# A change to a kernel

A Trainium2 kernel in Tile. Each change is traced through the code before it is run; then its result is given, and at the end why.

## The inputs

From the reference program:

~~~python
D_MODEL = 1024
BATCH = 1
SEQ = 2048
DEPTH = 1
D_MIX = D_MODEL
S5_WIDTH = D_MIX // 4
S5_GROUP = 16
S5_GROUPS = S5_WIDTH // S5_GROUP
S5_STATE = 64
S5_MIN_DECAY = 1e-4
GLA_WIDTH = D_MIX // 2
GLA_HEADS = 4
GLA_DV = GLA_WIDTH // GLA_HEADS
GLA_DK = GLA_DV // 2
GLA_KEY_WIDTH = GLA_HEADS * GLA_DK
GLA_GATE_RANK = 16
GLA_TAU = 16.0
GLA_CHUNK = 64
LRU_WIDTH = D_MIX - S5_WIDTH - GLA_WIDTH
LRU_BLOCKS = 8
LRU_BLOCK = LRU_WIDTH // LRU_BLOCKS
LRU_CONV = 4
LRU_C = 8.0
D_FF = 4 * D_MODEL
DEEPNORM_ALPHA = (2 * DEPTH) ** 0.25
DEEPNORM_BETA = (8 * DEPTH) ** -0.25
LN_EPS = 1e-5
RMS_EPS = 1e-6
SPLIT_SIZES = (S5_WIDTH, GLA_KEY_WIDTH, GLA_KEY_WIDTH, GLA_WIDTH, GLA_WIDTH,
               GLA_GATE_RANK, LRU_WIDTH, LRU_WIDTH)
D_IN = sum(SPLIT_SIZES)
kernel_name = 'hymba_style_s5_gla_rglru_deepnorm'
_first_inputs = setup_inputs
_narrow_inputs = setup_inputs
~~~

The reference program's inputs, by name, type and shape:

~~~text
x: float32 [1, 2048, 1024]
ln_in_g: float32 [1024]
ln_in_b: float32 [1024]
w_in: float32 [1, 1024, 2320]
s5_lambda_re: float32 [1, 16, 64]
s5_lambda_im: float32 [1, 16, 64]
s5_log_dt: float32 [1, 16]
s5_b_re: float32 [1, 16, 64, 16]
s5_b_im: float32 [1, 16, 64, 16]
s5_c_re: float32 [1, 16, 16, 64]
s5_c_im: float32 [1, 16, 16, 64]
s5_d: float32 [1, 256]
s5_w_glu: float32 [1, 256, 256]
gla_w_gate_up: float32 [1, 16, 256]
gla_b_gate: float32 [1, 256]
gla_norm_g: float32 [1, 128]
lru_conv_w: float32 [1, 4, 256]
lru_conv_b: float32 [1, 256]
lru_w_r: float32 [1, 8, 32, 32]
lru_b_r: float32 [1, 256]
lru_w_i: float32 [1, 8, 32, 32]
lru_b_i: float32 [1, 256]
lru_lambda: float32 [1, 256]
w_out: float32 [1, 1024, 1024]
ln1_g: float32 [1, 1024]
ln1_b: float32 [1, 1024]
mlp_w1: float32 [1, 1024, 4096]
mlp_w2: float32 [1, 4096, 1024]
ln2_g: float32 [1, 1024]
ln2_b: float32 [1, 1024]
~~~

## The kernel

This version passes the check below. Parts that the changes do not touch are left out, as marked.

~~~python
import math
from contextlib import ExitStack
import concourse.bass as bass
import concourse.tile as tile
from concourse import mybir
from concourse.masks import make_identity
from concourse._compat import with_exitstack
F32 = mybir.dt.float32
F32R = mybir.dt.float32r
I32 = mybir.dt.int32
AF = mybir.ActivationFunctionType
ALU = mybir.AluOpType
P = 128
SEQ = 2048
D = 1024
KD = D // P
DFF = 4096
ALPHA = 2.0 ** 0.25
LN_EPS = 1e-5
RMS_EPS = 1e-6
TAU_INV = 1.0 / 16.0
BLK = 512
NBLK = SEQ // BLK
C_U, C_Q, C_K, C_V, C_R, C_GZ, C_LX, C_LG = 0, 256, 512, 768, 1280, 1792, 1808, 2064
NCH = SEQ // 8
# ... lines 26 to 33 left out
):
    nc = tc.nc
    V, S, G, T = nc.vector, nc.scalar, nc.gpsimd, nc.tensor
    PSUM = bass.MemoryType.PSUM
# ... lines 38 to 40 left out
    w1_v = mlp_w1[0].rearrange("(k p) f -> p k f", p=P)
    def load(dst, src):
        nc.sync.dma_start(dst, src)
    def store(dst, src):
        nc.sync.dma_start(dst, src)
    def gload(dst, src):
        nc.gpsimd.dma_start(dst, src)
    gstore = gload
    const = ctx.enter_context(tc.tile_pool(name="const", bufs=1))
    dram = ctx.enter_context(tc.tile_pool(name="dram", bufs=1, space=bass.MemoryType.DRAM))
    actp = ctx.enter_context(tc.tile_pool(name="actp", bufs=1))
    wp = ctx.enter_context(tc.tile_pool(name="wp", bufs=4))
    rowp = ctx.enter_context(tc.tile_pool(name="rowp", bufs=2))
    wst = ctx.enter_context(tc.tile_pool(name="wst", bufs=2))
    gbp = ctx.enter_context(tc.tile_pool(name="gbp", bufs=2))
    smallp = ctx.enter_context(tc.tile_pool(name="smallp", bufs=4))
    ps_mm = ctx.enter_context(tc.tile_pool(name="ps_mm", bufs=4, space=PSUM))
    ps_tp = ctx.enter_context(tc.tile_pool(name="ps_tp", bufs=2, space=PSUM))
    ps_sm = ctx.enter_context(tc.tile_pool(name="ps_sm", bufs=2, space=PSUM))
    h_d = dram.tile([SEQ, D], F32, name="h_d")
    h1_d = dram.tile([SEQ, D], F32, name="h1_d")
    mix_d = dram.tile([KD, P, SEQ], F32, name="mix_d")
    u_d = dram.tile([SEQ, 256], F32, name="u_d")
    y_d = dram.tile([SEQ, 256], F32, name="y_d")
    s5w_d = dram.tile([P, 16, 5, P], F32, name="s5w_d")
    tab_d = dram.tile([P, 16, 2, NCH + 1], F32, name="tab_d")
    ident = const.tile([P, P], F32, name="ident")
    make_identity(nc, ident)
    cst = const.tile([P, 8], F32, name="cst")
# ... lines 70 to 72 left out
    act = actp.tile([P, 2, KD, 2, BLK], F32R, name="act")
    def f(ap):
        return ap.bitcast(F32)
    def split(pair, src):
        S.activation(pair[:, 0], src, AF.Copy)
        V.tensor_tensor(pair[:, 1], src, f(pair[:, 0]), op=ALU.subtract)
    def ln_gb(g_ap, b_ap, nm):
        g_t = gbp.tile([P, D], F32, tag="gb", name=f"g_{nm}")
        b_t = gbp.tile([P, D], F32, tag="gb", name=f"b_{nm}")
        load(g_t, g_ap.partition_broadcast(P))
        load(b_t, b_ap.partition_broadcast(P))
        return g_t, b_t
    def ln_row(r, gb, nm):
        st = smallp.tile([P, 2, 6], F32, tag="lnst", name=f"st_{nm}")
        for c in range(2):
            V.bn_stats(st[:, c, :], r[:, c * 512:(c + 1) * 512])
        mv = smallp.tile([P, 2], F32, tag="lnmv", name=f"mv_{nm}")
        V.bn_aggr(mv, st)
        rs = smallp.tile([P, 2], F32, tag="lnrs", name=f"rs_{nm}")
        V.tensor_scalar(rs[:, 0:1], mv[:, 1:2], LN_EPS, None, op0=ALU.add)
        G.tensor_tensor(rs[:, 1:2], rs[:, 0:1], mhalf_c, op=ALU.pow)
        V.scalar_tensor_tensor(r, r, mv[:, 0:1], gb[0], op0=ALU.subtract, op1=ALU.mult)
        V.scalar_tensor_tensor(r, r, rs[:, 1:2], gb[1], op0=ALU.mult, op1=ALU.add)
    def rows_to_act(r, half, t, nm):
        for kh in range(2):
            tp = ps_tp.tile([P, 4, P], F32, tag="tp", name=f"tp_{nm}_{kh}")
            for j in range(4):
                k = 4 * kh + j
                T.transpose(tp[:, j, :], r[:, k * P:(k + 1) * P], ident)
            hi = act[:, half, 4 * kh:4 * kh + 4, 0, t * P:(t + 1) * P]
            lo = act[:, half, 4 * kh:4 * kh + 4, 1, t * P:(t + 1) * P]
            S.activation(hi, tp, AF.Copy)
            V.tensor_tensor(lo, tp, f(hi), op=ALU.subtract)
    def col2(ap, nm):
        t = const.tile([P, 2], F32, name=nm)
        load(t, ap.rearrange("(c p) -> p c", p=P))
        return t
    gb_in = ln_gb(ln_in_g, ln_in_b, "in")
    def ln_in_rows(b):
        res = []
        for t in range(4):
            tok = b * BLK + t * P
            r = rowp.tile([P, D], F32, tag="row", name=f"xr_{b}_{t}")
            load(r, xf[tok:tok + P, :])
            ln_row(r, gb_in, f"in{b}_{t}")
            store(h_d[tok:tok + P, :], r)
            res.append(r)
        return res
    def unit(shape, srcs, nm):
        st = wst.tile([P] + shape, F32, tag="wst", name=f"st_{nm}")
        for ix, src in srcs:
            load(st[ix], src)
        pr = wp.tile([P, 2] + shape, F32R, tag="w", name=f"w_{nm}")
        split(pr, st)
        return pr
    ALL = slice(None)
    def unit_in(c0, w, k0=0, nk=KD, nm="w", c1=None, w1n=0):
        srcs = [((ALL, ALL, slice(0, w)), w_in_v[:, k0:k0 + nk, c0:c0 + w])]
        if w1n:
            srcs.append(((ALL, ALL, slice(w, w + w1n)), w_in_v[:, k0:k0 + nk, c1:c1 + w1n]))
        return unit([nk, w + w1n], srcs, nm)
    def lru_params():
        pr = {}
        pr["cb"] = col2(lru_conv_b[0], "lcb")
        pr["br"] = col2(lru_b_r[0], "lbr")
        pr["bi"] = col2(lru_b_i[0], "lbi")
        cw = const.tile([P, 2, 4], F32, name="lcw")
        for ct in range(2):
            for j in range(4):
                gload(cw[:, ct, j:j + 1], lru_conv_w[0][j, ct * P:(ct + 1) * P].rearrange("(p o) -> p o", o=1))
        pr["cw"] = cw
        bd = const.tile([P, 2, 2, P], F32, name="lbd")
        V.memset(bd, 0.0)
        for wi, w in enumerate((lru_w_r, lru_w_i)):
            for blk in range(8):
                ct, q = divmod(blk, 4)
                gload(bd[32 * q:32 * q + 32, ct, wi, 32 * q:32 * q + 32], w[0][blk])
        pr["bd"] = bd
        lam = col2(lru_lambda[0], "llam")
        e = const.tile([P, 2], F32, name="lru_e")
        w_ = const.tile([P, 8], F32, name="lru_w")
        V.tensor_scalar(w_[:, 0:2], lam, -1.0, None, op0=ALU.mult)
        V.tensor_tensor(w_[:, 2:4], lam, w_[:, 0:2], op=ALU.min)
        exp_acc(e, w_[:, 2:4], const, "lru", (P, 2))
        V.tensor_scalar(w_[:, 4:6], e, 2.0, None, op0=ALU.add)
        V.reciprocal(w_[:, 4:6], w_[:, 4:6])
        V.tensor_tensor(w_[:, 4:6], w_[:, 4:6], e, op=ALU.mult)
        z = w_[:, 4:6]
        V.tensor_tensor(w_[:, 6:8], z, z, op=ALU.mult)
        z2 = w_[:, 6:8]
        q_ = const.tile([P, 2], F32, name="lru_q")
        cf = [2.0 / (2 * i + 1) for i in range(8)]
        V.tensor_scalar(q_, z2, cf[7], None, op0=ALU.mult)
        for i in range(6, 0, -1):
            V.scalar_tensor_tensor(q_, q_, cf[i], z2, op0=ALU.add, op1=ALU.mult)
        V.scalar_tensor_tensor(q_, q_, cf[0], z, op0=ALU.add, op1=ALU.mult)
        c4 = const.tile([P, 2], F32, name="lru_c4")
        V.tensor_scalar(w_[:, 0:2], w_[:, 0:2], 0.0, None, op0=ALU.max)
        V.tensor_tensor(c4, q_, w_[:, 0:2], op=ALU.add)
        V.tensor_scalar(c4, c4, 4.0, None, op0=ALU.mult)
        pr["c4"] = c4
        c8n = const.tile([P, 2], F32, name="lru_c8n")
        V.tensor_scalar(c8n, c4, -2.0, None, op0=ALU.mult)
        pr["c8n"] = c8n
        carry = const.tile([P, 2], F32, name="lru_carry")
        V.memset(carry, 0.0)
        pr["carry"] = carry
        return pr
    MAGIC = 12582912.0
    def exp_acc(dst, src, pool, nm, shape):
        a = [pool.tile(list(shape), F32, name=f"ea{i}_{nm}") for i in range(4)]
        ni = pool.tile(list(shape), I32, name=f"eai_{nm}")
        xc, n, r, p = a
        V.tensor_scalar(xc, src, -88.0, 88.3, op0=ALU.max, op1=ALU.min)
        V.tensor_scalar(n, xc, 1.0 / math.log(2.0), MAGIC, op0=ALU.mult, op1=ALU.add)
        V.tensor_scalar(n, n, MAGIC, None, op0=ALU.subtract)
        V.scalar_tensor_tensor(r, n, -0.693359375, xc, op0=ALU.mult, op1=ALU.add)
        V.scalar_tensor_tensor(r, n, 2.12194440e-4, r, op0=ALU.mult, op1=ALU.add)
        V.tensor_scalar(p, r, 1.0 / 5040.0, None, op0=ALU.mult)
        for c in (1.0 / 720.0, 1.0 / 120.0, 1.0 / 24.0, 1.0 / 6.0, 0.5, 1.0):
            V.scalar_tensor_tensor(p, p, c, r, op0=ALU.add, op1=ALU.mult)
        V.tensor_scalar(ni, n, 127.0, 8388608.0, op0=ALU.add, op1=ALU.mult)
        V.tensor_scalar(p, p, 1.0, None, op0=ALU.add)
        V.tensor_tensor(dst, p, ni.bitcast(F32), op=ALU.mult)
    def gla_params():
        pr = {}
        bg = const.tile([P, 2], F32, name="gbg")
        gload(bg, gla_b_gate[0].rearrange("(c p) -> p c", p=P))
        pr["bg"] = bg
        ng = const.tile([P, 1], F32, name="gng")
        gload(ng, gla_norm_g[0].rearrange("(p o) -> p o", o=1))
        pr["ng"] = ng
        wgu = const.tile([16, 256], F32, name="wgu")
        gload(wgu, gla_w_gate_up[0])
        pr["wgu"] = wgu
        cm = const.tile([P, 4, 64], F32, name="cmask")
        V.memset(cm, 1.0)
        V.memset(cm[:, :, 0:1], 0.0)
        pr["cm"] = cm
        mk = const.tile([P, 1, 1, 64], I32, name="mk")
        mf = const.tile([P, 64], F32, name="mf")
        V.memset(mf, 1.0)
        for q in range(2):
            G.affine_select(mf[64 * q:64 * q + 64, :], mf[64 * q:64 * q + 64, :], pattern=[[1, 64]],
                            compare_op=ALU.is_ge, fill=0.0, base=0, channel_multiplier=-1)
        V.tensor_copy(mk[:, 0, 0, :], mf)
        pr["mk"] = mk
        lz = const.tile([P, 4, 2, 64], F32, name="lz")
        scb = const.tile([P, 2, 2, P], F32, name="scb")
        kz = const.tile([P, 2, 2, P], F32, name="kz")
        G.memset(lz, 0.0)
        G.memset(scb, 0.0)
        G.memset(kz, 0.0)
        pr["lz"], pr["scb"], pr["kz"] = lz, scb, kz
        return pr
    s5 = {}
    s5["rho"] = const.tile([P, 16], F32, name="s5rho")
    s5["carry"] = const.tile([P, 16], F32, name="s5carry")
    s5["apr"] = const.tile([P, 16, 9], F32, name="s5apr")
    s5["api"] = const.tile([P, 16, 9], F32, name="s5api")
    s5["bb1"] = None
    def dup_load(dst, src_pg):
        gload(dst[0:64], src_pg)
        gload(dst[64:128], src_pg)
    def s5_setup1(pool):
        def t16(nm):
            return pool.tile([P, 16], F32, name=f"s5_{nm}")
        def TT(o_, a, b, op):
            V.tensor_tensor(o_, a, b, op=op)
        lr, li, dtb, dt = t16("lr"), t16("li"), t16("dtb"), t16("dt")
        dup_load(lr, s5_lambda_re[0].rearrange("g p -> p g"))
        dup_load(li, s5_lambda_im[0].rearrange("g p -> p g"))
        gload(dtb, s5_log_dt[0].partition_broadcast(P))
        exp_acc(dt, dtb, pool, "dt", (P, 16))
        V.tensor_scalar(lr, lr, -1e-4, None, op0=ALU.min)
        lrdt, th, mag = t16("lrdt"), t16("th"), t16("mag")
# ... lines 249 to 267 left out
        ni = pool.tile([P, 16], I32, name="s5_ni")
        b0 = pool.tile([P, 16], I32, name="s5_b0")
        b1 = pool.tile([P, 16], I32, name="s5_b1")
# ... lines 271 to 324 left out
        b_1 = pool.tile([P, 16, 16], F32, name="s5_b1t")
        b_2 = pool.tile([P, 16, 16], F32, name="s5_b2t")
        tb = pool.tile([P, 16, 16], F32, name="s5_tb")
        br_v = s5_b_re[0].rearrange("g p c -> p g c")
        bi_v = s5_b_im[0].rearrange("g p c -> p g c")
        gload(b_1[0:64], br_v)
        gload(b_1[64:128], bi_v)
        gload(b_2[0:64], bi_v)
        gload(b_2[64:128], br_v)
        frb = fr.unsqueeze(2).to_broadcast([P, 16, 16])
        fib = fi.unsqueeze(2).to_broadcast([P, 16, 16])
        bb1, bb2 = s5["bb1"], s5["bb2"]
# ... lines 337 to 343 left out
        c1p, c2p = s5["c1p"], s5["c2p"]
        for hf in range(2):
            for o_, (a, b) in ((c1p, (s5_c_re, s5_c_im)), (c2p, (s5_c_im, s5_c_re))):
                ct_ = pool.tile([P, P], F32, tag="s5_cst", name="s5_cst")
                gload(ct_[:, 0:64], a[0][8 * hf:8 * hf + 8].rearrange("g c p -> (g c) p"))
                gload(ct_[:, 64:128], b[0][8 * hf:8 * hf + 8].rearrange("g c p -> (g c) p"))
                tp = ps_tp.tile([P, P], F32, tag="tp", name="s5_ctp")
# ... lines 351 to 354 left out
        lb = pool.tile([P, 16, 2, 17], F32, name="s5_lb")
        la = pool.tile([P, 16, 2, 17], F32, name="s5_la")
        wp_ = pool.tile([P, 16, 2, 8], F32, name="s5_wp")
        wq_ = pool.tile([P, 16, 2, 8], F32, name="s5_wq")
        def square(oc, os, ic, is_):
            TT(t1, ic, ic, ALU.mult)
            TT(t2, is_, is_, ALU.mult)
            TT(z, ic, is_, ALU.mult)
            TT(oc, t1, t2, ALU.subtract)
            V.tensor_scalar(os, z, 2.0, None, op0=ALU.mult)
        for _ in range(3):
# ... lines 366 to 385 left out
        for g in range(16):
            tb4 = pool.tile([P, 2, NCH + 1], F32, tag="s5_tab", name="s5_tab")
            p_ = pool.tile([P, 16, 16], F32, tag="s5_p", name="s5_p")
            q_ = pool.tile([P, 16, 16], F32, tag="s5_q", name="s5_q")
# ... lines 390 to 402 left out
            V.tensor_copy(tb4[:, 0, NCH:NCH + 1], la[:, g, 0, 16:17])
            V.tensor_scalar(tb4[:, 1, NCH:NCH + 1], la[:, g, 1, 16:17], -1.0, None, op0=ALU.mult)
            gstore(tab_d[:, g], tb4)
            if g % 2 == 1:
                yield
    def s5_setup2(pool):
        def TT(o_, a, b, op):
            V.tensor_tensor(o_, a, b, op=op)
        bb1, bb2, c1p, c2p = s5["bb1"], s5["bb2"], s5["c1p"], s5["c2p"]
        apr, api = s5["apr"], s5["api"]
        dsk = pool.tile([16, 16], F32, name="s5_dsk")
        gload(dsk, s5_d[0].rearrange("(g c) -> c g", c=16))
        aps = pool.tile([P, 16, 9], F32, name="s5_aps")
        V.tensor_copy(aps, api)
        V.tensor_scalar(aps[0:64], aps[0:64], -1.0, None, op0=ALU.mult)
        for bt in range(8):
            gs = slice(2 * bt, 2 * bt + 2)
            w5 = pool.tile([P, 2, 5, P], F32, tag="s5_w5", name="s5_w5", bufs=1)
            xa = pool.tile([P, 2, 8, 16], F32, tag="s5_xa", name="s5_xa")
            xb = pool.tile([P, 2, 9, 16], F32, tag="s5_xb", name="s5_xb")
            o1 = pool.tile([P, 2, 9, 16], F32, tag="s5_o1", name="s5_o1")
# ... lines 424 to 433 left out
            xr = pool.tile([P, 2, 8, 16], F32, tag="s5_xr", name="s5_xr")
            for d in range(8):
                V.tensor_copy(xr[:, :, 7 - d, :], xa[:, :, d, :])
            tp = ps_tp.tile([P, 2, P], F32, tag="tp", name="s5_xtp")
# ... lines 438 to 457 left out
            tps = ps_sm.tile([16, 2, P], F32, tag="sm", name="s5_tps")
# ... lines 459 to 462 left out
            tf = pool.tile([16, 2, P], F32, tag="s5_tf", name="s5_tf")
# ... lines 464 to 469 left out
            for i in range(8):
                gload(w5[16 * i:16 * i + 16, :, 2, 16 * i:P], tf[:, :, 0:P - 16 * i])
            gstore(s5w_d[:, gs], w5)
            yield
    gla = {}
    lru = {}
    def lru_unit(b, ct, xl, lg):
        pr = lru["p"]
        for s in range(2):
            o = 256 * s
            nm = f"{b}_{ct}_{s}"
            xc = lru["pool"].tile([P, 256], F32, tag="l_xc", name=f"xc_{nm}")
            V.tensor_scalar(xc, xl[:, o + 3:o + 259], pr["cw"][:, ct, 3:4], pr["cb"][:, ct:ct + 1],
                            op0=ALU.mult, op1=ALU.add)
            for j in range(3):
                V.scalar_tensor_tensor(xc, xl[:, o + j:o + j + 256], pr["cw"][:, ct, j:j + 1], xc,
                                       op0=ALU.mult, op1=ALU.add)
            ps = ps_sm.tile([P, 2, 256], F32, tag="sm", name=f"lps_{nm}")
            for wi in range(2):
                T.matmul(ps[:, wi, :], pr["bd"][:, ct, wi, :], xc, start=True, stop=True)
            rt = lru["pool"].tile([P, 256], F32, tag="l_r", name=f"lr_{nm}")
            gi = lru["pool"].tile([P, 256], F32, tag="l_gi", name=f"lgi_{nm}")
            pt = lru["pool"].tile([P, 256], F32, tag="l_p", name=f"lp_{nm}")
            S.activation(rt, ps[:, 0, :], AF.Sigmoid, bias=pr["br"][:, ct:ct + 1])
            S.activation(gi, ps[:, 1, :], AF.Sigmoid, bias=pr["bi"][:, ct:ct + 1])
            S.activation(pt, rt, AF.Exp, scale=pr["c8n"][:, ct:ct + 1])
            S.activation(rt, rt, AF.Tanh, scale=pr["c4"][:, ct:ct + 1])
            V.tensor_tensor(xc, xc, gi, op=ALU.mult)
            S.activation(gi, rt, AF.Sqrt)
            V.scalar_tensor_tensor(rt, pt, 1.0, rt, op0=ALU.add, op1=ALU.mult)
            V.scalar_tensor_tensor(xc, pt, 1.0, xc, op0=ALU.add, op1=ALU.mult)
            V.tensor_scalar(rt, rt, -1.0, 1.0, op0=ALU.mult, op1=ALU.add)
            V.tensor_tensor(xc, xc, gi, op=ALU.mult)
            V.tensor_tensor_scan(gi, rt, xc, pr["carry"][:, ct:ct + 1], op0=ALU.mult, op1=ALU.add)
            V.tensor_copy(pr["carry"][:, ct:ct + 1], gi[:, 255:256])
            V.tensor_tensor(gi, gi, lg[:, o:o + 256], op=ALU.mult)
            tok = b * BLK + o
            gstore(mix_d[6 + ct][:, tok:tok + 256], gi)
    def gla_unit(b, hp, s, q, k, v, gzT, sr, st):
# ... lines 509 to 511 left out
        nm = f"{b}_{hp}_{s}"
        pg = ps_sm.tile([P, 256], F32, tag="sm", name=f"pg_{nm}")
        T.matmul(pg, pr["wgu"][:, hp * P:hp * P + P], gzT[0:16, o:o + 256], start=True, stop=True)
        a_ = pool.tile([P, 256], F32, tag="g_a", name=f"ga_{nm}")
        b_ = pool.tile([P, 256], F32, tag="g_b", name=f"gb_{nm}")
        c_ = pool.tile([P, 256], F32, tag="g_c", name=f"gc_{nm}")
        d_ = pool.tile([P, 256], F32, tag="g_d", name=f"gd_{nm}")
        bg = pr["bg"][:, hp:hp + 1]
        S.activation(c_, pg, AF.Abs, bias=bg)
        V.tensor_scalar(b_, pg, bg, 0.0, op0=ALU.add, op1=ALU.min)
# ... lines 522 to 524 left out
        V.tensor_tensor_scan(a_, pr["cm"].rearrange("p c i -> p (c i)"), b_, 0.0, op0=ALU.mult, op1=ALU.add)
# ... lines 526 to 531 left out
        dec = smallp.tile([P, 4], F32, tag="g_dec", name=f"dec_{nm}")
# ... lines 533 to 540 left out
        ps = ps_sm.tile([P, 2, 2, 64], F32, tag="sm", name=f"gps_{nm}")
# ... lines 542 to 544 left out
        kt = ps_tp.tile([P, 2, P], F32, tag="tp", name=f"kt_{nm}")
# ... lines 546 to 554 left out
        up = ps_sm.tile([P, 4, P], F32, tag="sm", name=f"up_{nm}")
# ... lines 556 to 561 left out
        for c in range(4):
            states.append(st)
            ns = pool.tile([P, P], F32, tag=f"g_s", name=f"gs_{nm}_{c}", bufs=6)
# ... lines 565 to 569 left out
        ov = ps_sm.tile([P, 2, 2, P], F32, tag="sm", name=f"ov_{nm}")
# ... lines 571 to 579 left out
        ss = smallp.tile([P, 4], F32, tag="g_ss", name=f"ss_{nm}")
        on = pool.tile([P, 2, 2, P], F32, tag="g_on", name=f"on_{nm}")
# ... lines 582 to 588 left out
        ot = ps_tp.tile([P, 2, 2, P], F32, tag="tp", name=f"ot_{nm}")
# ... lines 590 to 592 left out
        mo = pool.tile([P, 2, 256], F32, tag="g_mo", name=f"mo_{nm}")
        tok = b * BLK + o
        for h in range(2):
            V.scalar_tensor_tensor(mo[:, h, :], ot[:, h].rearrange("p t i -> p (t i)"), pr["ng"],
                                   sr[h][:, o:o + 256], op0=ALU.mult, op1=ALU.mult)
            gstore(mix_d[2 + 2 * hp + h][:, tok:tok + 256], mo[:, h, :])
        return st
    def s5_batch(sb, bt):
        pool = s5["pool"]
        nm = f"{sb}_{bt}"
        t0 = sb * 1024
        k0 = sb * P
        w5 = pool.tile([P, 2, 5, P], F32, tag="s_w5", name=f"w5_{nm}")
        gload(w5, s5w_d[:, 2 * bt:2 * bt + 2])
        tb = pool.tile([P, 2, 2, P + 1], F32, tag="s_tab", name=f"tab_{nm}")
        gload(tb, tab_d[:, 2 * bt:2 * bt + 2, :, k0:k0 + P + 1])
        uk = pool.tile([P, 8, 32], F32, tag="s_u", name=f"uk_{nm}", bufs=2)
        gload(uk, u_d[t0:t0 + 1024, 32 * bt:32 * bt + 32].rearrange("(k j) c -> k j c", j=8))
        ug = pool.tile([P, 2, 8, 16], F32, tag="s_ug", name=f"ug_{nm}")
        S.activation(ug.rearrange("k g j c -> k j g c"), uk.rearrange("k j (g c) -> k j g c", c=16), AF.Copy)
        tp = ps_tp.tile([P, 2, P], F32, tag="tp", name=f"utp_{nm}")
        for j in range(2):
            T.transpose(tp[:, j, :], ug[:, j].rearrange("k j c -> k (j c)"), ident)
        uT = pool.tile([P, 2, P], F32, tag="s_uT", name=f"uT_{nm}")
        S.activation(uT, tp, AF.Copy)
        ps = ps_sm.tile([P, 2, 2, P], F32, tag="sm", name=f"sw_{nm}")
        for w in range(2):
            for j in range(2):
                T.matmul(ps[:, w, j, :], w5[:, j, w, :], uT[:, j, :], start=True, stop=True)
        m1 = pool.tile([P, 2, P], F32, tag="s_m1", name=f"m1_{nm}")
        m2 = pool.tile([P, 2, P], F32, tag="s_m2", name=f"m2_{nm}")
        gt = pool.tile([P, 2, P + 1], F32, tag="s_g", name=f"gt_{nm}")
        V.tensor_tensor(m1, ps[:, 0], tb[:, :, 0, 1:P + 1], op=ALU.mult)
        V.tensor_tensor(m2, ps[:, 1], tb[:, :, 1, 1:P + 1], op=ALU.mult)
        V.tensor_tensor(m1, m1, m2, op=ALU.add)
        cr = s5["carry"][:, 2 * bt:2 * bt + 2]
        V.tensor_copy(gt[:, :, 0], cr)
        for j in range(2):
            g = 2 * bt + j
            V.tensor_tensor_scan(gt[:, j, 1:P + 1], s5["rho"][:, g:g + 1].to_broadcast([P, P]), m1[:, j, :],
                                 s5["carry"][:, g:g + 1], op0=ALU.mult, op1=ALU.add)
        V.tensor_copy(cr, gt[:, :, P])
        V.tensor_tensor(m1, gt[:, :, 0:P], tb[:, :, 0, 0:P], op=ALU.mult)
        V.tensor_tensor(m2, gt[:, :, 0:P], tb[:, :, 1, 0:P], op=ALU.mult)
        py = ps_sm.tile([P, 2, P], F32, tag="sm", name=f"py_{nm}")
        for j in range(2):
            T.matmul(py[:, j, :], uT[:, j, :], w5[:, j, 2, :], start=True, stop=False)
            T.matmul(py[:, j, :], m1[:, j, :], w5[:, j, 3, :], start=False, stop=False)
            T.matmul(py[:, j, :], m2[:, j, :], w5[:, j, 4, :], start=False, stop=True)
        yk = pool.tile([P, 8, 2, 16], F32, tag="s_yk", name=f"yk_{nm}")
        S.activation(yk.rearrange("k j g c -> k g j c"), py.rearrange("k g (j c) -> k g j c", c=16),
                     AF.Gelu_apprx_tanh)
        gstore(y_d[t0:t0 + 1024, 32 * bt:32 * bt + 32].rearrange("(k j) c -> k j c", j=8),
              yk.rearrange("k j g c -> k j (g c)"))
    def s5_glu(sb):
        pool = s5["pool"]
        for q in range(4):
            tok = sb * 1024 + 256 * q
            nm = f"{sb}_{q}"
            tp = ps_tp.tile([P, 2, 256], F32, tag="tp", name=f"ytp_{nm}")
            for t in range(2):
                yr = pool.tile([P, 256], F32, tag="s_yr", name=f"yr_{nm}")
                gload(yr, y_d[tok + t * P:tok + t * P + P, :])
                for hf in range(2):
                    T.transpose(tp[:, hf, t * P:t * P + P], yr[:, hf * P:hf * P + P], ident)
            yT = pool.tile([P, 2, 256], F32, tag="s_yT", name=f"yT_{nm}")
            S.activation(yT, tp, AF.Copy)
            ps = ps_sm.tile([P, 2, 256], F32, tag="sm", name=f"glu_{nm}")
            for ct in range(2):
                for hf in range(2):
                    T.matmul(ps[:, ct, :], s5["wglu"][:, hf, ct * P:ct * P + P], yT[:, hf, :],
                             start=(hf == 0), stop=(hf == 1))
            sg = pool.tile([P, 2, 256], F32, tag="s_sg", name=f"sg_{nm}")
            S.activation(sg, ps, AF.Sigmoid)
            V.tensor_tensor(sg, sg, yT, op=ALU.mult)
            for ct in range(2):
                gstore(mix_d[ct][:, tok:tok + 256], sg[:, ct, :])
    def mm3(ps, lhs, rhs, first, last):
        T.matmul(ps, lhs[0], rhs[0], start=first, stop=False)
        T.matmul(ps, lhs[0], rhs[1], start=False, stop=False)
        T.matmul(ps, lhs[1], rhs[0], start=False, stop=last)
    def proj_T(units, half, nm):
        ps = ps_mm.tile([P, BLK], F32, tag="mm", name=f"pz_{nm}")
        i = 0
        for un, k0, nk in units:
            for k in range(nk):
                mm3(ps, (un[:, 0, k, :], un[:, 1, k, :]),
                    (act[:, half, k0 + k, 0, :], act[:, half, k0 + k, 1, :]), i == 0, i == KD - 1)
                i += 1
        return ps
    def proj_rows(units, half, t, n, nm):
        ps = ps_mm.tile([P, n], F32, tag="mm", name=f"pr_{nm}")
        i = 0
        tk = slice(t * P, t * P + P)
        for un, k0, nk in units:
            for k in range(nk):
                mm3(ps, (act[:, half, k0 + k, 0, tk], act[:, half, k0 + k, 1, tk]),
                    (un[:, 0, k, :], un[:, 1, k, :]), i == 0, i == KD - 1)
                i += 1
        return ps
    zpool = tc.tile_pool(name="glap", bufs=1)
    gpool = zpool.__enter__()
    lpool_cm = tc.tile_pool(name="lrup", bufs=1)
    lpool = lpool_cm.__enter__()
    gla["pool"] = gpool
    lru["pool"] = lpool
    rows = ln_in_rows(0)
    for t in range(4):
        rows_to_act(rows[t], 0, t, f"h0_{t}")
    lru["p"] = lru_params()
    gla["p"] = gla_params()
    wglu = const.tile([P, 2, 256], F32, name="wglu")
    load(wglu, s5_w_glu[0].rearrange("(h p) c -> p h c", p=P))
    s5["wglu"] = wglu
    su0_cm = tc.tile_pool(name="s5su0", bufs=1)
    su0 = su0_cm.__enter__()
    for nm in ("bb1", "bb2", "c1p", "c2p"):
        s5[nm] = su0.tile([P, 16, 16], F32, name=f"s5{nm}")
    su1_cm = tc.tile_pool(name="s5su1", bufs=1)
    su1 = s5_setup1(su1_cm.__enter__())
    bg_state = {"gen": su1, "stage": 0, "cm": su1_cm}
    def background():
        if bg_state["stage"] > 1:
            return
        try:
            next(bg_state["gen"])
        except StopIteration:
            bg_state["cm"].__exit__(None, None, None)
            bg_state["stage"] += 1
            if bg_state["stage"] == 1:
                bg_state["cm"] = tc.tile_pool(name="s5su2", bufs=1)
                bg_state["gen"] = s5_setup2(bg_state["cm"].__enter__())
            else:
                su0_cm.__exit__(None, None, None)
                bg_state["cm"] = tc.tile_pool(name="s5p", bufs=1)
                s5["pool"] = bg_state["cm"].__enter__()
# ... lines 729 to 731 left out
    def evac_lx(b, ct, ps):
        xl = lpool.tile([P, BLK + 3], F32, tag="l_x", name=f"xl_{b}_{ct}", bufs=2)
        if b == 0:
            V.memset(xl[:, 0:3], 0.0)
        else:
            V.tensor_copy(xl[:, 0:3], lru_halo[ct])
        S.activation(xl[:, 3:BLK + 3], ps, AF.Copy)
        ha = smallp.tile([P, 3], F32, tag=f"l_halo{ct}", name=f"halo_{b}_{ct}", bufs=2)
        V.tensor_copy(ha, xl[:, BLK:BLK + 3])
        lru_halo[ct] = ha
        return xl
    def group_lru(sb, ct):
        ux = unit_in(C_LX + ct * P, P, nm=f"lx{ct}_{sb}")
        ug = unit_in(C_LG + ct * P, P, nm=f"lg{ct}_{sb}")
        for half in range(2):
            b = 2 * sb + half
            xl = evac_lx(b, ct, proj_T([(ux, 0, KD)], half, f"lx{ct}_{b}"))
            pg = proj_T([(ug, 0, KD)], half, f"lg{ct}_{b}")
            lg = lpool.tile([P, BLK], F32, tag="l_g", name=f"lg_{b}_{ct}", bufs=2)
            S.activation(lg, pg, AF.Gelu_apprx_tanh)
            lru_unit(b, ct, xl, lg)
            background()
    def group_v(sb, hp):
        c0 = C_V + 256 * hp
        if hp == 0:
            units = [(unit_in(c0, 256, k0, nk, f"v0_{sb}_{k0}", C_GZ, 16), k0, nk)
                     for k0, nk in ((0, 3), (3, 3), (6, 2))]
        else:
            units = [(unit_in(c0, 256, k0, 4, f"v1_{sb}_{k0}"), k0, 4) for k0 in (0, 4)]
        for half in range(2):
            b = 2 * sb + half
            v = gpool.tile([P, 4, 256], F32, tag="g_v", name=f"v_{b}_{hp}", bufs=2)
            z["v", b, hp] = v
            if hp == 0:
                gr = gpool.tile([P, 4, 16], F32, tag="g_gr", name=f"gr_{b}")
                gzp = ps_tp.tile([16, BLK], F32, tag="tp", name=f"gzp_{b}")
            for t in range(4):
                ps = proj_rows(units, half, t, 272 if hp == 0 else 256, f"v{hp}_{b}_{t}")
                S.activation(v[:, t, :], ps[:, 0:256], AF.Copy)
                if hp == 0:
                    S.activation(gr[:, t, :], ps[:, 256:272], AF.Copy)
                    T.transpose(gzp[:, t * P:t * P + P], gr[:, t, :], ident)
            if hp == 0:
                gzT = gpool.tile([16, BLK], F32, tag="g_gz", name=f"gzT_{b}", bufs=2)
                S.activation(gzT, gzp, AF.Copy)
                z["gz", b] = gzT
            background()
    def group_qk(sb, hp):
        uq = unit_in(C_Q + hp * P, P, nm=f"q{hp}_{sb}")
        uk = unit_in(C_K + hp * P, P, nm=f"k{hp}_{sb}")
        for half in range(2):
            b = 2 * sb + half
            for nm, un, sc in (("q", uq, 0.125), ("k", uk, 1.0)):
                ps = proj_T([(un, 0, KD)], half, f"{nm}{hp}_{b}")
                t = gpool.tile([P, BLK], F32, tag=f"g_{nm}", name=f"{nm}_{b}_{hp}", bufs=2)
                S.activation(t, ps, AF.Copy, scale=sc)
                z[nm, b, hp] = t
            background()
    def group_r(sb, hp):
        us = [unit_in(C_R + (2 * hp + h) * P, P, nm=f"r{2 * hp + h}_{sb}") for h in range(2)]
        for half in range(2):
            b = 2 * sb + half
            sr = []
            for h in range(2):
                ps = proj_T([(us[h], 0, KD)], half, f"r{2 * hp + h}_{b}")
                t = gpool.tile([P, BLK], F32, tag="g_sr", name=f"sr_{b}_{hp}_{h}", bufs=3)
                S.activation(t, ps, AF.Silu)
                sr.append(t)
            for s in range(2):
                gstate[hp] = gla_unit(b, hp, s, z["q", b, hp], z["k", b, hp], z["v", b, hp], z["gz", b], sr,
                                      gstate[hp])
            background()
    def group_u(sb):
        units = [(unit_in(C_U, 256, k0, 4, f"u_{sb}_{k0}"), k0, 4) for k0 in (0, 4)]
        for half in range(2):
            b = 2 * sb + half
            for t in range(4):
                ps = proj_rows(units, half, t, 256, f"u_{b}_{t}")
                ur = smallp.tile([P, 256], F32, tag="u_row", name=f"ur_{b}_{t}", bufs=2)
                S.activation(ur, ps, AF.Copy)
                tok = b * BLK + t * P
                gstore(u_d[tok:tok + P, :], ur)
    rows1 = ln_in_rows(1)
    for t in range(4):
        rows_to_act(rows1[t], 1, t, f"h1_{t}")
    group_lru(0, 0)
    group_lru(0, 1)
    group_v(0, 0)
    group_qk(0, 0)
    group_r(0, 0)
    group_v(0, 1)
    group_qk(0, 1)
    rows2 = ln_in_rows(2)
    group_r(0, 1)
    group_u(0)
    while bg_state["stage"] < 2:
        background()
    for t in range(4):
        rows_to_act(rows2[t], 0, t, f"h2_{t}")
    rows3 = ln_in_rows(3)
    for t in range(4):
        rows_to_act(rows3[t], 1, t, f"h3_{t}")
    for bt in range(8):
        s5_batch(0, bt)
    s5_glu(0)
    group_u(1)
    for bt in range(8):
        s5_batch(1, bt)
    group_v(1, 0)
    s5_glu(1)
    group_qk(1, 0)
    group_r(1, 0)
    group_v(1, 1)
    group_qk(1, 1)
    group_r(1, 1)
    group_lru(1, 0)
    group_lru(1, 1)
    bg_state["cm"].__exit__(None, None, None)
    lpool_cm.__exit__(None, None, None)
    zpool.__exit__(None, None, None)
    rowb_cm = tc.tile_pool(name="rowb", bufs=5)
    rowb = rowb_cm.__enter__()
    gb1 = ln_gb(ln1_g[0], ln1_b[0], "ln1")
    for b in range(NBLK):
        half = b % 2
        for k in range(0, KD, 2):
            st = wst.tile([P, 2, BLK], F32, tag="wst", name=f"mx_{b}_{k}")
# ... lines 859 to 862 left out
        for t in range(4):
            r = rowb.tile([P, D], F32, tag="rowb", name=f"hr_{b}_{t}")
# ... lines 865 to 867 left out
        for dh in range(2):
            ds_ = slice(dh * 512, dh * 512 + 512)
            pss = [ps_mm.tile([P, 512], F32, tag="mm", name=f"po_{b}_{dh}_{t}") for t in range(4)]
# ... lines 871 to 886 left out
    hidp = ctx.enter_context(tc.tile_pool(name="hidp", bufs=6))
    accp = ctx.enter_context(tc.tile_pool(name="accp", bufs=8))
    gb2 = None
    FB = 256
    NFB = DFF // FB
    def load_h1T(sb):
        for half in range(2):
            for t in range(4):
                tok = (2 * sb + half) * BLK + t * P
                r = rowp.tile([P, D], F32, tag="row", name=f"h1r_{sb}_{half}_{t}")
                load(r, h1_d[tok:tok + P, :])
                rows_to_act(r, half, t, f"h1T{sb}_{half}_{t}")
    load_h1T(0)
    for sb in range(2):
        accs = []
        for t in range(8):
            a = accp.tile([P, D], F32, tag="acc", name=f"acc_{sb}_{t}")
# ... lines 904 to 908 left out
        for fb in range(NFB):
# ... lines 910 to 914 left out
            for th in range(2):
                for fi in range(2):
                    ps = ps_mm.tile([P, BLK], F32, tag="mm", name=f"ph_{sb}_{fb}_{th}_{fi}")
# ... lines 918 to 920 left out
                    hd = hidp.tile([P, 2, BLK], F32R, tag="hid", name=f"hid_{sb}_{fb}_{th}_{fi}")
                    rl = hidp.tile([P, BLK], F32, tag="rl", name=f"rl_{sb}_{fb}_{th}_{fi}", bufs=2)
# ... lines 923 to 933 left out
            for t in range(8):
                th, tt = divmod(t, 4)
                tk = slice(tt * P, tt * P + P)
                for dh in range(2):
                    ds_ = slice(dh * 512, dh * 512 + 512)
                    ps = ps_mm.tile([P, 512], F32, tag="mm", name=f"pf_{sb}_{fb}_{t}_{dh}")
# ... lines 940 to 952 left out
_INS = ['x', 'ln_in_g', 'ln_in_b', 'w_in', 's5_lambda_re', 's5_lambda_im', 's5_log_dt',
# ... lines 954 to 957 left out
_OUTS = [((1, 2048, 1024), 'float32')]
def kernel(**inputs):
# ... lines 960 to 966 left out
    for name in _INS:
        a = _np.ascontiguousarray(inputs[name])
        arrays[f"in_{name}_dram"] = a
        args.append(nc.dram_tensor(f"in_{name}_dram", a.shape, _mybir.dt.from_np(a.dtype), kind="ExternalInput").ap())
    for i, (shape, dtype) in enumerate(_OUTS):
        dt = _mybir.dt.from_np(_np.dtype(dtype))
        args.append(nc.dram_tensor(f"out_{i}_dram", shape, dt, kind="ExternalOutput").ap())
# ... lines 974 to 979 left out
~~~

## The check

Each version is built for the chip and then run in the instruction-level simulator with its race detector on. The run must end, and the outputs must be finite and agree with the reference within bounds. A version can fail by a data race, a semaphore race, a deadlock, NaN or inf, wrong values, a read of memory that it has not written, or a refusal by the build. The simulator fills memory that was never written with NaN and refuses most reads of bytes that still belong to an earlier tile. Tile gives a tile its slot at its first write; tiles of one tag take their slots in the order in which the code first writes them, while other ready work may be reordered; a deadlock over slots is found when the kernel is built.

## Change 1, to the kernel above

~~~diff
--- before.py
+++ after.py
@@ -108,16 +108,14 @@
         load(t, ap.rearrange("(c p) -> p c", p=P))
         return t
     gb_in = ln_gb(ln_in_g, ln_in_b, "in")
-    def ln_in_rows(b):
-        res = []
+    def fill_act(b):
         for t in range(4):
             tok = b * BLK + t * P
             r = rowp.tile([P, D], F32, tag="row", name=f"xr_{b}_{t}")
             load(r, xf[tok:tok + P, :])
             ln_row(r, gb_in, f"in{b}_{t}")
             store(h_d[tok:tok + P, :], r)
-            res.append(r)
-        return res
+            rows_to_act(r, b % 2, t, f"h{b}_{t}")
     def unit(shape, srcs, nm):
         st = wst.tile([P] + shape, F32, tag="wst", name=f"st_{nm}")
         for ix, src in srcs:
@@ -139,14 +137,14 @@
         cw = const.tile([P, 2, 4], F32, name="lcw")
         for ct in range(2):
             for j in range(4):
-                gload(cw[:, ct, j:j + 1], lru_conv_w[0][j, ct * P:(ct + 1) * P].rearrange("(p o) -> p o", o=1))
+                load(cw[:, ct, j:j + 1], lru_conv_w[0][j, ct * P:(ct + 1) * P].rearrange("(p o) -> p o", o=1))
         pr["cw"] = cw
         bd = const.tile([P, 2, 2, P], F32, name="lbd")
         V.memset(bd, 0.0)
         for wi, w in enumerate((lru_w_r, lru_w_i)):
             for blk in range(8):
                 ct, q = divmod(blk, 4)
-                gload(bd[32 * q:32 * q + 32, ct, wi, 32 * q:32 * q + 32], w[0][blk])
+                load(bd[32 * q:32 * q + 32, ct, wi, 32 * q:32 * q + 32], w[0][blk])
         pr["bd"] = bd
         lam = col2(lru_lambda[0], "llam")
         e = const.tile([P, 2], F32, name="lru_e")
@@ -197,13 +195,13 @@
     def gla_params():
         pr = {}
         bg = const.tile([P, 2], F32, name="gbg")
-        gload(bg, gla_b_gate[0].rearrange("(c p) -> p c", p=P))
+        load(bg, gla_b_gate[0].rearrange("(c p) -> p c", p=P))
         pr["bg"] = bg
         ng = const.tile([P, 1], F32, name="gng")
-        gload(ng, gla_norm_g[0].rearrange("(p o) -> p o", o=1))
+        load(ng, gla_norm_g[0].rearrange("(p o) -> p o", o=1))
         pr["ng"] = ng
         wgu = const.tile([16, 256], F32, name="wgu")
-        gload(wgu, gla_w_gate_up[0])
+        load(wgu, gla_w_gate_up[0])
         pr["wgu"] = wgu
         cm = const.tile([P, 4, 64], F32, name="cmask")
         V.memset(cm, 1.0)
@@ -232,8 +230,8 @@
     s5["api"] = const.tile([P, 16, 9], F32, name="s5api")
     s5["bb1"] = None
     def dup_load(dst, src_pg):
-        gload(dst[0:64], src_pg)
-        gload(dst[64:128], src_pg)
+        load(dst[0:64], src_pg)
+        load(dst[64:128], src_pg)
     def s5_setup1(pool):
         def t16(nm):
             return pool.tile([P, 16], F32, name=f"s5_{nm}")
@@ -242,7 +240,7 @@
         lr, li, dtb, dt = t16("lr"), t16("li"), t16("dtb"), t16("dt")
         dup_load(lr, s5_lambda_re[0].rearrange("g p -> p g"))
         dup_load(li, s5_lambda_im[0].rearrange("g p -> p g"))
-        gload(dtb, s5_log_dt[0].partition_broadcast(P))
+        load(dtb, s5_log_dt[0].partition_broadcast(P))
         exp_acc(dt, dtb, pool, "dt", (P, 16))
         V.tensor_scalar(lr, lr, -1e-4, None, op0=ALU.min)
         lrdt, th, mag = t16("lrdt"), t16("th"), t16("mag")
@@ -327,10 +325,10 @@
         tb = pool.tile([P, 16, 16], F32, name="s5_tb")
         br_v = s5_b_re[0].rearrange("g p c -> p g c")
         bi_v = s5_b_im[0].rearrange("g p c -> p g c")
-        gload(b_1[0:64], br_v)
-        gload(b_1[64:128], bi_v)
-        gload(b_2[0:64], bi_v)
-        gload(b_2[64:128], br_v)
+        load(b_1[0:64], br_v)
+        load(b_1[64:128], bi_v)
+        load(b_2[0:64], bi_v)
+        load(b_2[64:128], br_v)
         frb = fr.unsqueeze(2).to_broadcast([P, 16, 16])
         fib = fi.unsqueeze(2).to_broadcast([P, 16, 16])
         bb1, bb2 = s5["bb1"], s5["bb2"]
@@ -345,8 +343,8 @@
         for hf in range(2):
             for o_, (a, b) in ((c1p, (s5_c_re, s5_c_im)), (c2p, (s5_c_im, s5_c_re))):
                 ct_ = pool.tile([P, P], F32, tag="s5_cst", name="s5_cst")
-                gload(ct_[:, 0:64], a[0][8 * hf:8 * hf + 8].rearrange("g c p -> (g c) p"))
-                gload(ct_[:, 64:128], b[0][8 * hf:8 * hf + 8].rearrange("g c p -> (g c) p"))
+                load(ct_[:, 0:64], a[0][8 * hf:8 * hf + 8].rearrange("g c p -> (g c) p"))
+                load(ct_[:, 64:128], b[0][8 * hf:8 * hf + 8].rearrange("g c p -> (g c) p"))
                 tp = ps_tp.tile([P, P], F32, tag="tp", name="s5_ctp")
                 T.transpose(tp, ct_, ident)
                 V.tensor_copy(o_[:, 8 * hf:8 * hf + 8, :].rearrange("p g c -> p (g c)"), tp)
@@ -402,7 +400,7 @@
             V.scalar_tensor_tensor(os, p_, -1.0, q_, op0=ALU.mult, op1=ALU.subtract)
             V.tensor_copy(tb4[:, 0, NCH:NCH + 1], la[:, g, 0, 16:17])
             V.tensor_scalar(tb4[:, 1, NCH:NCH + 1], la[:, g, 1, 16:17], -1.0, None, op0=ALU.mult)
-            gstore(tab_d[:, g], tb4)
+            store(tab_d[:, g], tb4)
             if g % 2 == 1:
                 yield
     def s5_setup2(pool):
@@ -411,13 +409,13 @@
         bb1, bb2, c1p, c2p = s5["bb1"], s5["bb2"], s5["c1p"], s5["c2p"]
         apr, api = s5["apr"], s5["api"]
         dsk = pool.tile([16, 16], F32, name="s5_dsk")
-        gload(dsk, s5_d[0].rearrange("(g c) -> c g", c=16))
+        load(dsk, s5_d[0].rearrange("(g c) -> c g", c=16))
         aps = pool.tile([P, 16, 9], F32, name="s5_aps")
         V.tensor_copy(aps, api)
         V.tensor_scalar(aps[0:64], aps[0:64], -1.0, None, op0=ALU.mult)
         for bt in range(8):
             gs = slice(2 * bt, 2 * bt + 2)
-            w5 = pool.tile([P, 2, 5, P], F32, tag="s5_w5", name="s5_w5", bufs=1)
+            w5 = pool.tile([P, 2, 5, P], F32, tag="s5_w5", name="s5_w5", bufs=2)
             xa = pool.tile([P, 2, 8, 16], F32, tag="s5_xa", name="s5_xa")
             xb = pool.tile([P, 2, 9, 16], F32, tag="s5_xb", name="s5_xb")
             o1 = pool.tile([P, 2, 9, 16], F32, tag="s5_o1", name="s5_o1")
@@ -468,8 +466,8 @@
                                        tf[:, j, 0:16], op0=ALU.mult, op1=ALU.add)
             V.memset(w5[:, :, 2, :], 0.0)
             for i in range(8):
-                gload(w5[16 * i:16 * i + 16, :, 2, 16 * i:P], tf[:, :, 0:P - 16 * i])
-            gstore(s5w_d[:, gs], w5)
+                load(w5[16 * i:16 * i + 16, :, 2, 16 * i:P], tf[:, :, 0:P - 16 * i])
+            store(s5w_d[:, gs], w5)
             yield
     gla = {}
     lru = {}
@@ -602,9 +600,9 @@
         nm = f"{sb}_{bt}"
         t0 = sb * 1024
         k0 = sb * P
-        w5 = pool.tile([P, 2, 5, P], F32, tag="s_w5", name=f"w5_{nm}")
+        w5 = pool.tile([P, 2, 5, P], F32, tag="s_w5", name=f"w5_{nm}", bufs=2)
         gload(w5, s5w_d[:, 2 * bt:2 * bt + 2])
-        tb = pool.tile([P, 2, 2, P + 1], F32, tag="s_tab", name=f"tab_{nm}")
+        tb = pool.tile([P, 2, 2, P + 1], F32, tag="s_tab", name=f"tab_{nm}", bufs=2)
         gload(tb, tab_d[:, 2 * bt:2 * bt + 2, :, k0:k0 + P + 1])
         uk = pool.tile([P, 8, 32], F32, tag="s_u", name=f"uk_{nm}", bufs=2)
         gload(uk, u_d[t0:t0 + 1024, 32 * bt:32 * bt + 32].rearrange("(k j) c -> k j c", j=8))
@@ -644,14 +642,14 @@
                      AF.Gelu_apprx_tanh)
         gstore(y_d[t0:t0 + 1024, 32 * bt:32 * bt + 32].rearrange("(k j) c -> k j c", j=8),
               yk.rearrange("k j g c -> k j (g c)"))
-    def s5_glu(sb):
+    def s5_glu(sb, q):
         pool = s5["pool"]
-        for q in range(4):
+        if True:
             tok = sb * 1024 + 256 * q
             nm = f"{sb}_{q}"
             tp = ps_tp.tile([P, 2, 256], F32, tag="tp", name=f"ytp_{nm}")
             for t in range(2):
-                yr = pool.tile([P, 256], F32, tag="s_yr", name=f"yr_{nm}")
+                yr = pool.tile([P, 256], F32, tag="s_ug", name=f"yr_{nm}")
                 gload(yr, y_d[tok + t * P:tok + t * P + P, :])
                 for hf in range(2):
                     T.transpose(tp[:, hf, t * P:t * P + P], yr[:, hf * P:hf * P + P], ident)
@@ -696,41 +694,39 @@
     lpool = lpool_cm.__enter__()
     gla["pool"] = gpool
     lru["pool"] = lpool
-    rows = ln_in_rows(0)
-    for t in range(4):
-        rows_to_act(rows[t], 0, t, f"h0_{t}")
+    fill_act(0)
     lru["p"] = lru_params()
     gla["p"] = gla_params()
     wglu = const.tile([P, 2, 256], F32, name="wglu")
     load(wglu, s5_w_glu[0].rearrange("(h p) c -> p h c", p=P))
     s5["wglu"] = wglu
-    su0_cm = tc.tile_pool(name="s5su0", bufs=1)
-    su0 = su0_cm.__enter__()
-    for nm in ("bb1", "bb2", "c1p", "c2p"):
-        s5[nm] = su0.tile([P, 16, 16], F32, name=f"s5{nm}")
-    su1_cm = tc.tile_pool(name="s5su1", bufs=1)
-    su1 = s5_setup1(su1_cm.__enter__())
-    bg_state = {"gen": su1, "stage": 0, "cm": su1_cm}
-    def background():
-        if bg_state["stage"] > 1:
-            return
-        try:
-            next(bg_state["gen"])
-        except StopIteration:
-            bg_state["cm"].__exit__(None, None, None)
-            bg_state["stage"] += 1
-            if bg_state["stage"] == 1:
-                bg_state["cm"] = tc.tile_pool(name="s5su2", bufs=1)
-                bg_state["gen"] = s5_setup2(bg_state["cm"].__enter__())
-            else:
-                su0_cm.__exit__(None, None, None)
-                bg_state["cm"] = tc.tile_pool(name="s5p", bufs=1)
-                s5["pool"] = bg_state["cm"].__enter__()
+    def s5_work():
+        with tc.tile_pool(name="s5su0", bufs=1) as su0:
+            for nm in ("bb1", "bb2", "c1p", "c2p"):
+                s5[nm] = su0.tile([P, 16, 16], F32, name=f"s5{nm}")
+            with tc.tile_pool(name="s5su1", bufs=1) as su1:
+                yield from s5_setup1(su1)
+            with tc.tile_pool(name="s5su2", bufs=1) as su2:
+                yield from s5_setup2(su2)
+        with tc.tile_pool(name="s5p", bufs=1) as s5["pool"]:
+            for sb in range(2):
+                while ("u", sb) not in z:
+                    yield
+                for bt in range(8):
+                    s5_batch(sb, bt)
+                    yield
+                for q in range(4):
+                    s5_glu(sb, q)
+                    yield
+    s5_gen = s5_work()
+    def background(n=1):
+        for _ in range(n):
+            next(s5_gen, None)
     z = {}
     lru_halo = {}
     gstate = {0: None, 1: None}
     def evac_lx(b, ct, ps):
-        xl = lpool.tile([P, BLK + 3], F32, tag="l_x", name=f"xl_{b}_{ct}", bufs=2)
+        xl = lpool.tile([P, BLK + 3], F32, tag="l_x", name=f"xl_{b}_{ct}", bufs=1)
         if b == 0:
             V.memset(xl[:, 0:3], 0.0)
         else:
@@ -740,25 +736,25 @@
         V.tensor_copy(ha, xl[:, BLK:BLK + 3])
         lru_halo[ct] = ha
         return xl
-    def group_lru(sb, ct):
+    def col_lru(sb, ct):
         ux = unit_in(C_LX + ct * P, P, nm=f"lx{ct}_{sb}")
         ug = unit_in(C_LG + ct * P, P, nm=f"lg{ct}_{sb}")
-        for half in range(2):
+        def do(half):
             b = 2 * sb + half
             xl = evac_lx(b, ct, proj_T([(ux, 0, KD)], half, f"lx{ct}_{b}"))
             pg = proj_T([(ug, 0, KD)], half, f"lg{ct}_{b}")
-            lg = lpool.tile([P, BLK], F32, tag="l_g", name=f"lg_{b}_{ct}", bufs=2)
+            lg = lpool.tile([P, BLK], F32, tag="l_g", name=f"lg_{b}_{ct}")
             S.activation(lg, pg, AF.Gelu_apprx_tanh)
             lru_unit(b, ct, xl, lg)
-            background()
-    def group_v(sb, hp):
+        return do
+    def col_v(sb, hp):
         c0 = C_V + 256 * hp
         if hp == 0:
             units = [(unit_in(c0, 256, k0, nk, f"v0_{sb}_{k0}", C_GZ, 16), k0, nk)
                      for k0, nk in ((0, 3), (3, 3), (6, 2))]
         else:
             units = [(unit_in(c0, 256, k0, 4, f"v1_{sb}_{k0}"), k0, 4) for k0 in (0, 4)]
-        for half in range(2):
+        def do(half):
             b = 2 * sb + half
             v = gpool.tile([P, 4, 256], F32, tag="g_v", name=f"v_{b}_{hp}", bufs=2)
             z["v", b, hp] = v
@@ -770,40 +766,42 @@
                 S.activation(v[:, t, :], ps[:, 0:256], AF.Copy)
                 if hp == 0:
                     S.activation(gr[:, t, :], ps[:, 256:272], AF.Copy)
+            if hp == 0:
+                for t in range(4):
                     T.transpose(gzp[:, t * P:t * P + P], gr[:, t, :], ident)
-            if hp == 0:
                 gzT = gpool.tile([16, BLK], F32, tag="g_gz", name=f"gzT_{b}", bufs=2)
                 S.activation(gzT, gzp, AF.Copy)
                 z["gz", b] = gzT
-            background()
-    def group_qk(sb, hp):
+        return do
+    def col_qk(sb, hp):
         uq = unit_in(C_Q + hp * P, P, nm=f"q{hp}_{sb}")
         uk = unit_in(C_K + hp * P, P, nm=f"k{hp}_{sb}")
-        for half in range(2):
+        def do(half):
             b = 2 * sb + half
             for nm, un, sc in (("q", uq, 0.125), ("k", uk, 1.0)):
                 ps = proj_T([(un, 0, KD)], half, f"{nm}{hp}_{b}")
                 t = gpool.tile([P, BLK], F32, tag=f"g_{nm}", name=f"{nm}_{b}_{hp}", bufs=2)
                 S.activation(t, ps, AF.Copy, scale=sc)
                 z[nm, b, hp] = t
-            background()
-    def group_r(sb, hp):
+        return do
+    def col_r(sb, hp):
         us = [unit_in(C_R + (2 * hp + h) * P, P, nm=f"r{2 * hp + h}_{sb}") for h in range(2)]
-        for half in range(2):
+        def do(half):
             b = 2 * sb + half
             sr = []
             for h in range(2):
                 ps = proj_T([(us[h], 0, KD)], half, f"r{2 * hp + h}_{b}")
-                t = gpool.tile([P, BLK], F32, tag="g_sr", name=f"sr_{b}_{hp}_{h}", bufs=3)
+                t = gpool.tile([P, BLK], F32, tag="g_sr", name=f"sr_{b}_{hp}_{h}", bufs=2)
                 S.activation(t, ps, AF.Silu)
                 sr.append(t)
             for s in range(2):
                 gstate[hp] = gla_unit(b, hp, s, z["q", b, hp], z["k", b, hp], z["v", b, hp], z["gz", b], sr,
                                       gstate[hp])
-            background()
-    def group_u(sb):
+                background()
+        return do
+    def col_u(sb):
         units = [(unit_in(C_U, 256, k0, 4, f"u_{sb}_{k0}"), k0, 4) for k0 in (0, 4)]
-        for half in range(2):
+        def do(half):
             b = 2 * sb + half
             for t in range(4):
                 ps = proj_rows(units, half, t, 256, f"u_{b}_{t}")
@@ -811,42 +809,38 @@
                 S.activation(ur, ps, AF.Copy)
                 tok = b * BLK + t * P
                 gstore(u_d[tok:tok + P, :], ur)
-    rows1 = ln_in_rows(1)
-    for t in range(4):
-        rows_to_act(rows1[t], 1, t, f"h1_{t}")
-    group_lru(0, 0)
-    group_lru(0, 1)
-    group_v(0, 0)
-    group_qk(0, 0)
-    group_r(0, 0)
-    group_v(0, 1)
-    group_qk(0, 1)
-    rows2 = ln_in_rows(2)
-    group_r(0, 1)
-    group_u(0)
-    while bg_state["stage"] < 2:
-        background()
-    for t in range(4):
-        rows_to_act(rows2[t], 0, t, f"h2_{t}")
-    rows3 = ln_in_rows(3)
-    for t in range(4):
-        rows_to_act(rows3[t], 1, t, f"h3_{t}")
-    for bt in range(8):
-        s5_batch(0, bt)
-    s5_glu(0)
-    group_u(1)
-    for bt in range(8):
-        s5_batch(1, bt)
-    group_v(1, 0)
-    s5_glu(1)
-    group_qk(1, 0)
-    group_r(1, 0)
-    group_v(1, 1)
-    group_qk(1, 1)
-    group_r(1, 1)
-    group_lru(1, 0)
-    group_lru(1, 1)
-    bg_state["cm"].__exit__(None, None, None)
+            if half == 1:
+                z["u", sb] = True
+        return do
+    def group(sb, cols, between=None):
+        for half in range(2):
+            for do in cols:
+                do(half)
+                background(nbg[sb])
+            if between is not None:
+                between(half)
+    nbg = (2, 1)
+    g0 = [col_u(0), col_qk(0, 0)]
+    fill_act(1)
+    group(0, g0)
+    group(0, [col_v(0, 0)])
+    group(0, [col_r(0, 0)])
+    group(0, [col_lru(0, 0)])
+    group(0, [col_v(0, 1)])
+    group(0, [col_qk(0, 1)])
+    group(0, [col_r(0, 1), col_lru(0, 1)], lambda half: fill_act(2 + half))
+    group(1, [col_u(1), col_qk(1, 0)])
+    group(1, [col_v(1, 0)])
+    group(1, [col_r(1, 0)])
+    group(1, [col_v(1, 1)])
+    group(1, [col_qk(1, 1)])
+    group(1, [col_r(1, 1)])
+    group(1, [col_lru(1, 0)])
+    group(1, [col_lru(1, 1)])
+    left = 0
+    for _ in s5_gen:
+        left += 1
+    print("S5 pieces left over:", left)
     lpool_cm.__exit__(None, None, None)
     zpool.__exit__(None, None, None)
     rowb_cm = tc.tile_pool(name="rowb", bufs=5)
~~~

### Trace

1. Hunks in order.
- `ln_in_rows` becomes `fill_act(b)`: each `row` tile (rowp, 2 slots) goes straight to `rows_to_act(r, b % 2, ...)`, writing `act`.
- `lru_params`, `gla_params`, `dup_load`, `s5_setup1`, `s5_setup2`: `gload`/`gstore` become `load`/`store` (sync queue); `s5_w5` gets bufs=2 in s5su2.
- `s5_batch`: `s_w5`, `s_tab` get bufs=2.
- `s5_glu(sb, q)`: one q per call; `yr` takes tag `s_ug`.
- `s5_work` generator opens s5su0/1/2 and s5p; `background(n)` steps it; `z["u", sb]` gates the batches.
- `l_x`, `l_g` drop to 1 slot, `g_sr` to 2.
- `group_*` become `col_*` closures: weight units (tag `w`, 4 slots) are made at creation; the `gzp` transposes move after the t loop.
- New call order, with `fill_act(2 + half)` between halves.

2. Moved DMAs. Are they legal on sync? All are fp32 to fp32 without accumulate, so nothing in them needs the software queue. The Trainium skill, "DMA: Bandwidth & Descriptors", caps sync DMAs at 65,535 descriptors per engine. `dup_load` moves 64×16 = 1024 elements, `dsk` 256. `store(s5w_d[:, gs], w5)` is 128 rows of 2×5×128 contiguous values. All are far below the cap. The `w5 <- tf` copy takes partitions from dim 0 on both sides.

3. `act` reuse. `fill_act(2)` overwrites half 0. Has every sb=0 reader of half 0 been traced? The last group is `[col_r(0, 1), col_lru(0, 1)]`: both `do(0)` run, then `between(0)`. All earlier groups finished both halves. `do(1)` reads only `act[:, 1]`, then `fill_act(3)` follows. Block b=1 is filled by `fill_act(1)` before `group(0, g0)`. Writes follow the old reads and precede the new ones, closed by `between(half)` standing after the `cols` loop.

4. Tag `w`, 4 slots. g0 holds 2 u units + uq + uk = 4, all released after half 1. `col_v(0,0)` needs 3, `col_r`/`col_lru` 2 each, the merged group 2+2 = 4. Each column is created only after the previous `group` call has returned, so its slots wait on readers that are earlier in the code. No group exceeds 4.

5. GLA tags. `g_q`, `g_k`, `g_v`, `g_gz` have 2 slots. For sb=0: qk(0,0), v(0,0) write b=0,1; r(0,0) reads them; v(0,1), qk(0,1) write after r(0,0). `gz` of b=0,1 lives to r(0,1); `col_v(1,0)` writes b=2,3 later. For sb=1, qk(1,0) follows r(0,1). `g_sr` holds 2 tiles per half, both read by the two `gla_unit` calls of that half before the next half writes. Two slots suffice.

6. LRU tags. `xl` with one slot: the halo comes from `lru_halo[ct]`, a separate `l_halo` tile, so the new `xl` reads nothing of the old one. `xl` and `lg` are last read in `lru_unit(b, ...)`, ahead of the next write in code. The order per ct is still b = 0,1,2,3, so `carry` and the halo chain hold; the `b == 0` memset covers the first three columns.

7. PSUM. `gzp` [16, 512] is first written by the moved transposes, all four after `gr[:, 0..3]` are written, and `gzT` reads it whole. `background()` inside `col_r` falls after `gla_unit` returns. The body of `gla_unit` is partly left out; it returns only the SBUF state `st`. A piece `s5_batch` uses `ps` then `py` (tag `sm`, 2 slots), each read inside the piece. No held slot crosses a step by the printed lines.

8. Gating. `z` is assigned before the first `next`. `z["u", 0]` is set in g0 half 1, long before setup ends. Steps in sb=0: g0 8, v 4, r 4+4, lru 4, v 4, qk 4, last group 12, total 44. Setup yields at least 8+8 = 16, then 12 pieces; later steps spin on `while ("u", sb) not in z`. For sb=1 the flag is set after the stores of blocks 2 and 3; about 23 steps then remain for 12 pieces, and the final loop drains the rest. `s5_batch(sb, ·)` reads `u_d` rows 1024·sb onward, all traced as written. `s5_glu(sb, q)` reads `y_d` after all 8 batches. The pools open inside lpool and close before `lpool_cm.__exit__`, keeping nesting order.

9. `yr` under `s_ug`. `ug` is 2×8×16×4 = 1024 B, `yr` 256×4 = 1024 B; both use the pool's 1 slot. `ug` is released after its transposes, `yr` after its two. Order of first writes: ug ×8, yr ×8, ug ×8, yr ×8, each read before the next is written. Every `yr` is filled whole by its `gload`.

10. SBUF change per partition.
- Freed for all phases: `l_x` 2060 B (2080 padded), `l_g` 2048, `g_sr` 2048; 6176 B.
- s5su2: `s5_w5` adds 5120 B, less than 6176, net −1056.
- s5p: `s_w5` +5120, `s_tab` 2×2×129×4 = 2064 (2080 padded), `s_yr` −1024; +6176 B against 6176 B freed, net 0.
The pool nesting is as before, so no phase grows if padding is 32 B; unpadded the net is 6160 − 6156 = +4 B. The full total cannot be formed from the printed lines.

11. Queue blocking. Setup stores and the `w5 <- tf` copies now sit on the sync queue among weight loads and wait on VectorE. Can that close a cycle? Each waits only on instructions earlier in the code, and steps 4 to 9 found every slot released by earlier code, so code order is a valid schedule. In `fill_act`, `rows_to_act` reads `r` before row t+2 needs the slot, shortening the old hold. Same-queue completion order is not relied on: the DMA page states that DMAs on one queue are unordered, and `tab_d`, `s5w_d`, `u_d` are pool tiles whose write-to-read edges Tile tracks.

12. Second slot of `s5_w5`. Is each tile written whole before `store(s5w_d[:, gs], w5)`? Plane 2 is cleared by `V.memset(w5[:, :, 2, :], 0.0)` each trip, then rows 16i..16i+15, columns 16i..127 are copied. The writers of planes 0, 1, 3, 4 are left out; each trip made a fresh tile already, so the slot count does not alter coverage.

13. Weighing. No certain fault was found. Possible ones, in order: SBUF space, balanced to about zero in step 10; a slot deadlock from reordering, with `w` exactly full at 4. The riskiest new access is `fill_act(2)` overwriting `act[:, 0]`, closed by `between(half)` running after both `do(0)` calls. The forecast is a pass.

Verdict before the run: it passes the check (chance of passing: 73 in 100).

### Result

The version passed the check.

## Why change 1 passed

A near version produced NaN or inf:

~~~text
NonfiniteError: u_d_90 has 32768 nan elements, 100%
~~~

From that version to this one:

~~~diff
--- before.py
+++ after.py
@@ -711,4 +711,6 @@
         with tc.tile_pool(name="s5p", bufs=1) as s5["pool"]:
             for sb in range(2):
+                while ("u", sb) not in z:
+                    yield
                 for bt in range(8):
                     s5_batch(sb, bt)
@@ -808,4 +810,6 @@
                 tok = b * BLK + t * P
                 gstore(u_d[tok:tok + P, :], ur)
+            if half == 1:
+                z["u", sb] = True
         return do
     def group(sb, cols, between=None):
~~~

The weakest place is the read of `u_d` in `s5_batch`. The change moves it into a generator that `background` steps by count, unrelated to when `col_u` runs. The rule comes from the builder and the message. Tile takes its read-after-write edges from the order in which the code traces accesses, so a load traced before the stores gets no edge to them. The simulator fills memory that was never written with NaN.

`while ("u", sb) not in z` holds the batches until `z["u", sb] = True`, which follows the last `gstore(u_d[tok:tok + P, :], ur)` of half 1.

The near version lacks both lines. Its message counts 32768 elements, all NaN, which is 1024×32: one `uk` load. The message does not name the batch, but it is likely `s5_batch(1, 0)`. The sb=0 groups give 44 steps, while setup takes 16 printed yields and the sb=0 work 12. So the generator reaches sb=1 before `col_u(1)` has stored rows 1024 to 2047. The earlier kernel was protected by plain order: `group_u(1)` stood before `s5_batch(1, bt)`. On a chip that load would fetch stale DRAM (not run).

The trace in hindsight. The forecast was right. Step 8 decided it: 44 steps against 16 + 12, the surplus spinning on `while ("u", sb) not in z`. Step 8's "about 23 steps then remain" is one short: after the flag come 2 + 2 + 6 + 2 + 2 + 6 + 2 + 2 = 24. Step 13 named `fill_act(2)` the riskiest access, whereas the near version failed at the `u_d` gate. Steps 7 and 12, and the yield count in step 8, rested on left-out lines; step 10 guessed the padding. The pass settles step 13's doubts over SBUF space and a slot deadlock on `w`.

To carry over. When a consumer of a DRAM scratch tile moves into a generator stepped by a count, count the steps and check that each load is traced after the stores it needs. An explicit flag set after the last store keeps that order whatever the count.
